# A change to a kernel

A Trainium2 kernel in Tile. Each change is traced through the code before it is run; then its result is given, and at the end why.

## The inputs

From the reference program:

~~~python
D_MODEL = 1024
BATCH = 1
SEQ = 512
DEPTH = 1
D_MIX = D_MODEL
D_NSA = D_MIX // 2
D_CONV = D_MIX - D_NSA
HEAD_DIM = 64
N_HEADS = D_NSA // HEAD_DIM
N_KV = 2
REP = N_HEADS // N_KV
KV_W = N_KV * HEAD_DIM
N_GATES = 3 * N_HEADS
D_IN = D_NSA + 6 * KV_W + N_GATES + 3 * D_CONV
L_CMP = 32
S_CMP = 16
L_SLC = 64
N_SEL = 16
WINDOW = 512
Q_BLOCK = 128
CMP_HIDDEN = 256
CONV_W = 3
D_FF = 2816
N_BUCKETS = 32
MAX_DIST = 128
RMS_EPS = 1e-6
NEG = -1e30
FORCE_BONUS = 1e4
kernel_name = "hybrid_nsa_shortconv_convffn_block"
_drawn_inputs = setup_inputs
def setup_inputs(seed: int = 0) -> dict:
    key = jax.random.key(seed)
    ks = jax.random.split(key, 20)
    def nrm(k, shape, scale):
        return jax.random.normal(k, shape, jnp.float32) * scale
    return {
        'x': nrm(ks[0], (BATCH, SEQ, D_MODEL), 1.0),
        'norm_mix_pre': 1.0 + nrm(ks[1], (DEPTH, D_MODEL), 0.05),
        'norm_mix_post': 1.0 + nrm(ks[2], (DEPTH, D_MODEL), 0.05),
        'norm_ffn_pre': 1.0 + nrm(ks[3], (DEPTH, D_MODEL), 0.05),
        'norm_ffn_post': 1.0 + nrm(ks[4], (DEPTH, D_MODEL), 0.05),
        'w_in': nrm(ks[5], (DEPTH, D_MODEL, D_IN), D_MODEL ** -0.5),
        'pe_cmp_k': nrm(ks[6], (DEPTH, L_CMP, HEAD_DIM), 0.5),
        'pe_cmp_v': nrm(ks[7], (DEPTH, L_CMP, HEAD_DIM), 0.5),
        'w_cmp_k1': nrm(ks[8], (DEPTH, L_CMP * HEAD_DIM, CMP_HIDDEN), (L_CMP * HEAD_DIM) ** -0.5),
        'w_cmp_k2': nrm(ks[9], (DEPTH, CMP_HIDDEN, HEAD_DIM), CMP_HIDDEN ** -0.5),
        'w_cmp_v1': nrm(ks[10], (DEPTH, L_CMP * HEAD_DIM, CMP_HIDDEN), (L_CMP * HEAD_DIM) ** -0.5),
        'w_cmp_v2': nrm(ks[11], (DEPTH, CMP_HIDDEN, HEAD_DIM), CMP_HIDDEN ** -0.5),
        'rel_bias': nrm(ks[12], (N_HEADS, N_BUCKETS), 0.5),
        'conv_mix_w': nrm(ks[13], (DEPTH, CONV_W, D_CONV), CONV_W ** -0.5),
        'w_out': nrm(ks[14], (DEPTH, D_MIX, D_MODEL), D_MIX ** -0.5),
        'w_ffn_up': nrm(ks[15], (DEPTH, D_MODEL, 2 * D_FF), D_MODEL ** -0.5),
        'ffn_conv_w': nrm(ks[16], (DEPTH, CONV_W, 2 * D_FF), CONV_W ** -0.5),
        'w_ffn_down': nrm(ks[17], (DEPTH, D_FF, D_MODEL), D_FF ** -0.5),
    }
def setup_inputs(seed=0):
    import zlib
    import numpy as np
    out = dict(_drawn_inputs(seed))
    spreads = {}
    factors = {'pe_cmp_k': 3.597}
    for name, (base, spread) in spreads.items():
        noise = np.random.default_rng([zlib.crc32(name.encode()), seed]).standard_normal(out[name].shape)
        drawn = base * np.exp(spread * noise) if base else spread * noise
        out[name] = jnp.asarray(drawn.astype(out[name].dtype))
    for name, factor in factors.items():
        out[name] = (out[name] * factor).astype(out[name].dtype)
    return out
~~~

## The kernel

This version passes the check below.

~~~python
import math
from contextlib import ExitStack
from itertools import chain
import numpy as np
import concourse.bass as bass
import concourse.tile as tile
from concourse import mybir
from concourse._compat import with_exitstack
from concourse.masks import make_identity
F32 = mybir.dt.float32
F32R = mybir.dt.float32r
AF = mybir.ActivationFunctionType
ALU = mybir.AluOpType
AX = mybir.AxisListType
S = 512
D = 1024
P = 128
NT = S // P
KT = D // P
HD = 64
NH = 8
NG = 2
NB = 32
NCMP = 31
DFF = 2816
NF = DFF // P
EPS = 1e-6
BIG = 1e30
TRV, OLD, PTAP = 3, 1, ()
CB = lambda m, s, p: s
CS = lambda n, i, g, bs: i > 0 and g == 1 and bs[0] == 0
FEXP, FIN = 1.0, 0.5
NWARM, NB1, PRB = 13, 8, 3
LOADS = "T0 w T1 T2 w T3 T4 T5 w v T6 T7 w w x0 x1 x2 x3 s0 w s1"
POOL_LO = {f"c1_{c}" for c in range(0, 8, 2)} | {"v1"}
T_TILES = 20
def f32(ap):
    return ap.bitcast(F32)
class Stream:
    def __init__(self, nc, raw, ring, items, loads=3, splits=2):
        self.nc, self.raw, self.ring, self.items = nc, raw, ring, items
        self.loads, self.splits = loads, splits
        self.raws, self.tiles = [], []
        self.at = 0
        self.pool_lo = set()
        self.other = {}
    def _load(self):
        n = len(self.raws)
        src, cols, name = self.items[n][:3]
        t = self.raw.tile([P, 1024], F32, tag="raw", name=f"raw_{name}")
        self.nc.sync.dma_start(t[:, :cols], src)
        self.raws.append(t)
    def _split(self):
        n = len(self.tiles)
        _, cols, name = self.items[n][:3]
        pool, tag, bufs = self.other.get(name, (self.ring, "ring", None))
        t = pool.tile([P, 2, 1024], F32R, tag=tag, bufs=bufs, name=f"w_{name}")
        self.nc.scalar.activation(t[:, 0, :cols], self.raws[n][:, :cols], AF.Copy)
        eng = self.nc.gpsimd if name in self.pool_lo else self.nc.vector
        eng.tensor_tensor(t[:, 1, :cols], self.raws[n][:, :cols], f32(t[:, 0, :cols]),
                                     op=ALU.subtract)
        self.tiles.append(t)
    def ahead(self, splits, loads):
        last = len(self.items)
        while len(self.tiles) < min(self.at + splits, last):
            while len(self.raws) <= len(self.tiles):
                self._load()
            self._split()
        while len(self.raws) < min(self.at + loads, last):
            self._load()
    def next(self, ahead=None):
        ahead = self.splits if ahead is None else ahead
        self.ahead(1, 1)
        t = self.tiles[self.at]
        self.at += 1
        self.ahead(ahead, ahead + self.loads)
        return t
@with_exitstack
def block_kernel(ctx: ExitStack, tc: tile.TileContext, a, out):
    nc = tc.nc
    MM = nc.tensor.matmul
    act = nc.scalar.activation
    const = ctx.enter_context(tc.tile_pool(name="const", bufs=1))
    rawp = ctx.enter_context(tc.tile_pool(name="rawp", bufs=3))
    ringp = ctx.enter_context(tc.tile_pool(name="ringp", bufs=4))
    hpool = ctx.enter_context(tc.tile_pool(name="hpool", bufs=1))
    ps = ctx.enter_context(tc.tile_pool(name="ps", bufs=1, space=bass.MemoryType.PSUM))
    dram = ctx.enter_context(tc.tile_pool(name="dram", bufs=1, space=bass.MemoryType.DRAM))
    def bank(tag, bufs, name):
        return ps.tile([P, 512], F32, tag=tag, bufs=bufs, name=name)
    mm_bank = lambda name: bank("mm", 3, name)
    sc_bank = lambda name: bank("sc", 2, name)
    pt_bank = lambda name: bank("pt", 2, name)
    o_bank = lambda name: bank("o", 1, name)
    def split(hi, lo, src):
        act(hi, src, AF.Copy)
        nc.vector.tensor_tensor(lo, src, f32(hi), op=ALU.subtract)
    VK = [0, 2, 5, KT]
    items = [(a["w_v"][:, 280 * VK[n]:280 * VK[n + 1]], 280 * (VK[n + 1] - VK[n]), f"v{n}") for n in range(3)]
    wt = lambda n, name: (a["w_t"][n].rearrange("p k c -> p (k c)"), 1024, name)
    c1 = lambda c: (a["w_c1"][c].rearrange("p l c -> p (l c)"), 1024, f"c1_{c}")
    items += [wt(2, "k0"), wt(3, "k1"), wt(4, "q0"), wt(5, "q1"), wt(0, "c0"), wt(1, "c1")]
    items += [c1(0), c1(1), wt(6, "q2"), c1(2), c1(3), wt(7, "q3")] + [c1(c) for c in range(4, 8)]
    items += [wt(n, f"t{n}") for n in range(8, T_TILES)]
    OK = [4, 5, 6, 7, 0, 1, 2, 3]
    items += [(a["w_o"][k * P:(k + 1) * P, :], 1024, f"o{k}") for k in OK]
    UP = [m + h * NF for m in range(NF) for h in range(2)]
    items += [(a["w_u"][m].rearrange("p k c -> p (k c)"), 1024, f"u{m}") for m in UP]
    items += [(a["w_d"][f * P:(f + 1) * P, :], 1024, f"d{f}") for f in range(NF)]
    W = Stream(nc, rawp, ringp, items)
    W.pool_lo |= POOL_LO
    def mm3(dst, wh, wl, xh, xl, first, last):
        MM(dst, wh, xh, start=first, stop=False)
        MM(dst, wh, xl, start=False, stop=False)
        MM(dst, wl, xh, start=False, stop=last)
    opool_cm = tc.tile_pool(name="opool", bufs=2)
    opool = opool_cm.__enter__()
    ph1_cm = tc.tile_pool(name="ph1", bufs=1)
    ph1 = ph1_cm.__enter__()
    def r16(name, dt=F32):
        return ph1.tile([P, 4096], dt, tag="r16", bufs=3, name=name)
    def t2(name):
        return ph1.tile([P, 520], F32, tag="t2", bufs=3, name=name)
    startup = tc.manual_schedule()
    startup.__enter__()
    first = const.tile([P, 1], F32, name="first")
    nc.vector.memset(first, 0.0)
    act(first, first, AF.Exp)
    gT = const.tile([P, KT], F32, name="gT")
    nc.sync.dma_start(gT, a["g_mix_pre"])
    xT = r16("xT").rearrange("p (k s) -> p k s", k=KT)
    xt = r16("xt").rearrange("p (t d) -> p t d", t=NT)
    oh = t2("oh")
    relT = const.tile([NB, NH], F32, name="relT")
    nc.sync.dma_start(oh[:NB, :S], a["onehot"])
    nc.sync.dma_start(relT, a["relT"])
    zero = ph1.tile([P, S], F32R, tag="pth", bufs=2, name="zero")
    nc.vector.memset(f32(zero), 0.0)
    wu = mm_bank("wu")
    for n in range(NWARM):
        MM(wu, zero[:, :P], zero, start=n == 0, stop=n == NWARM - 1)
        if n == NB1:
            pb = mm_bank("pb")
            MM(pb[:NH, :], relT, oh[:NB, :S], start=True, stop=True)
    vec = t2("vec")
    act(vec[:NH, :S], pb[:NH, :], AF.Copy, scale=-1.0)
    vbig = ph1.tile([NH, P], F32, tag="gz", bufs=1, name="vbig")
    nc.gpsimd.memset(vbig, BIG)
    vd = dram.tile([NH, 640], F32, name="vd")
    vrows = [dram.tile([P, 4 * 640], F32, name=f"vrows{n}") for n in range(2)]
    for what in LOADS.split():
        if what == "w":
            W.ahead(0, len(W.raws) + 1)
        elif what == "v":
            nc.sync.dma_start(vd[:, :S], vec[:NH, :S])
            nc.sync.dma_start(vd[:, S:], vbig)
        elif what[0] == "s":
            n = int(what[1])
            nc.sync.dma_start(vrows[n], bass.AP(tensor=vd.tensor, offset=vd.offset + n * 4 * 640,
                                                ap=[[0, P], [1, 4 * 640]]))
        elif what[0] == "T":
            k = int(what[1])
            nc.sync.dma_start(xT[:, k, :], a["xT"][k * P:(k + 1) * P, :])
        else:
            t = int(what[1])
            nc.sync.dma_start(xt[:, t, :], a["x"][t * P:(t + 1) * P, :])
    mhalf = const.tile([P, 1], F32, name="mhalf")
    nc.gpsimd.memset(mhalf, -0.5)
    ident = const.tile([P, P], F32, name="ident")
    make_identity(nc, ident)
    zc = [ph1.tile([P, NH, 32], F32, name=f"zc{n}") for n in range(2)]
    bd = ph1.tile([P, 2, 4, P], F32R, name="bd")
    for z in zc:
        nc.gpsimd.memset(z, 0.0)
    nc.gpsimd.memset(f32(bd), 0.0)
    G = const.tile([P, NT, 24], F32, name="G")
    KC = const.tile([P, 2, NG, 32], F32R, name="KC")
    VC = const.tile([P, NG, 2, HD], F32R, name="VC")
    def rstd_of(sa, sb, name):
        r = const.tile([P, 1], F32, tag="rstd", bufs=4, name=name)
        if sb is None:
            nc.gpsimd.tensor_scalar(r, sa, 1.0, EPS, op0=ALU.mult, op1=ALU.add)
        else:
            nc.gpsimd.tensor_scalar(r, sa, sb, EPS, op0=ALU.add, op1=ALU.add)
        nc.gpsimd.tensor_tensor(r, r, mhalf, op=ALU.pow)
        return r
    def stat(name):
        return const.tile([P, 2], F32, tag="stat", bufs=8, name=name)
    hT = hpool.tile([P, 2, KT, S], F32R, name="hT", tag="hT")
    def transposes(t, q, src, name):
        tr = pt_bank(f"tr_{name}_{t}_{q}")
        for k in range(4):
            nc.tensor.transpose(tr[:, k * P:(k + 1) * P],
                                src[:, (4 * q + k) * P:(4 * q + k + 1) * P], ident)
        return tr.rearrange("p (k c) -> p k c", k=4)
    def split_turned(dst, t, q, tr):
        split(dst[:, 0, 4 * q:4 * q + 4, t * P:(t + 1) * P], dst[:, 1, 4 * q:4 * q + 4, t * P:(t + 1) * P], tr)
    def transposed(dst, t, src, name):
        for q in range(2):
            split_turned(dst, t, q, transposes(t, q, src, name))
    V2 = ph1.tile([P, NT, 2, NG, 2, HD], F32R, name="V2")
    R = const.tile([P, 2, NT], F32, name="R")
    Rb = ph1.tile([P, S], F32, name="Rb")
    ones = ph1.tile([P, P], F32, tag="ptl", bufs=2, name="ones")
    nc.gpsimd.memset(ones, 1.0)
    pvs = [o_bank("pv0"), sc_bank("pv1"), sc_bank("pv2"), pt_bank("pv3")]
    wv = []
    for k in range(KT):
        act(hT[:, 0, k, :], xT[:, k, :], AF.Copy, scale=gT[:, k:k + 1])
        nc.vector.scalar_tensor_tensor(hT[:, 1, k, :], xT[:, k, :], gT[:, k:k + 1], f32(hT[:, 0, k, :]),
                                       op0=ALU.mult, op1=ALU.subtract)
        if k == 6:
            W.ahead(1, 1)
        if k in VK:
            wv.append(W.next(0))
        w, kk = wv[-1], k - VK[len(wv) - 1]
        mv = w[:, :, kk * 280:kk * 280 + 280]
        for t in range(NT):
            pv, tok = pvs[t][:, :280], slice(t * P, (t + 1) * P)
            MM(pv, hT[:, 0, k, tok], mv[:, 0], start=k == 0, stop=False)
            MM(pv, hT[:, 1, k, tok], mv[:, 0], start=False, stop=False)
            MM(pv, hT[:, 0, k, tok], mv[:, 1], start=False, stop=k == KT - 1)
    dgs = ph1.tile([P, S], F32, tag="pth", bufs=2, name="dgs")
    def square1(t):
        ss = stat(f"ss_{t}")
        act(xt[:, t, :], xt[:, t, :], AF.Square, scale=1.0 / 32.0, accum_out=ss[:, 0:1])
        nc.gpsimd.tensor_scalar(ss[:, 0:1], ss[:, 0:1], 1.0, EPS, op0=ALU.mult, op1=ALU.add)
        nc.gpsimd.tensor_tensor(R[:, 0, t:t + 1], ss[:, 0:1], mhalf, op=ALU.pow)
        nc.vector.tensor_scalar(dgs[:, t * P:(t + 1) * P], ident, R[:, 0, t:t + 1], None, op0=ALU.mult)
    def proj_steps(p, w, k0=0, k1=KT):
        for k in range(k0, k1):
            c = slice(k * P, (k + 1) * P)
            mm3(p, w[:, 0, c], w[:, 1, c], hT[:, 0, k, :], hT[:, 1, k, :], k == 0, k == KT - 1)
            yield
    def proj(name, ahead=None):
        p = mm_bank(f"pp_{name}")
        for _ in proj_steps(p, W.next(ahead)):
            pass
        return p
    W.ahead(2, 3)
    for t in range(NT):
        square1(t)
    W.ahead(3, 3)
    pk = [proj("k0", 0), proj("k1", 0)]
    pq = pt_bank("pp_q0")
    wq = W.next(0)
    W.ahead(1, 2)
    for _ in proj_steps(pq, wq, 0, PRB):
        pass
    prb = mm_bank("prb")
    MM(prb, ones, dgs, start=True, stop=True)
    act(Rb, prb, AF.Copy)
    for _ in proj_steps(pq, wq, PRB, KT):
        pass
    nc.vector.tensor_scalar(R[:, 1], R[:, 0], -1.0, None, op0=ALU.mult)
    U = r16("U").rearrange("p (h u) -> p h u", h=NH)
    for n, v in enumerate(vrows):
        nc.sync.dma_start(U[:, 4 * n:4 * n + 4, :], bass.AP(tensor=v.tensor, offset=v.offset + P - 1,
                                                            ap=[[4 * 640 - 1, P], [640, 4], [1, S]]))
    def v_out(t):
        pv = pvs[t]
        r = R[:, 0, t:t + 1]
        src = pv[:, :256].rearrange("p (b d) -> p b d", d=HD)
        v2 = V2[:, t].rearrange("p b g s d -> p (b g) s d")
        act(v2[:, :, 0, :], src, AF.Copy, scale=r)
        nc.vector.scalar_tensor_tensor(v2[:, :, 1, :], src, r, f32(v2[:, :, 0, :]), op0=ALU.mult, op1=ALU.subtract)
        e = const.tile([P, 24], F32, tag="ge", bufs=2, name=f"ge_{t}")
        act(e, pv[:, 256:280], AF.Exp, scale=R[:, 1, t:t + 1])
        nc.vector.tensor_scalar(e, e, 1.0, None, op0=ALU.add)
        nc.vector.reciprocal(G[:, t, :], e)
    startup.__exit__(None, None, None)
    convw = const.tile([P, 4, 3], F32, name="convw")
    ffnw = const.tile([P, 2 * NF, 3], F32, name="ffnw")
    peT = const.tile([P, 2, 16], F32, name="peT")
    nc.sync.dma_start(peT, a["pe"])
    nc.sync.dma_start(convw, a["conv_w"])
    nc.sync.dma_start(ffnw, a["ffn_w"])
    rmask = const.tile([P, 1], F32, name="rmask")
    nc.gpsimd.memset(rmask, 1.0)
    nc.gpsimd.memset(rmask[:NCMP], 0.0)
    def normed(p, name):
        t = t2(name)[:, :S]
        nc.vector.tensor_tensor(t, p, Rb, op=ALU.mult)
        return t
    KK = r16("KK", F32R).rearrange("p (g s j b c) -> p g s j b c", g=NG, s=2, j=NT, b=2)
    for b in range(2):
        t = normed(pk[b], f"kt{b}")
        for g in range(NG):
            own = slice(g * HD, (g + 1) * HD)
            oth = slice((1 - g) * HD, (2 - g) * HD)
            src = t[own, :].rearrange("p (j c) -> p j c", j=NT)
            split(KK[own, g, 0, :, b, :], KK[own, g, 1, :, b, :], src)
            nc.sync.dma_start(f32(KK[oth, g, :, :, b, :]), f32(KK[own, g, :, :, b, :]))
    for t in range(NT):
        v_out(t)
    Q2 = r16("Q2", F32R).rearrange("p (h t) -> p h t", h=NH)
    def queries(qa, p):
        p = normed(p, f"qt{qa}")
        for e in range(2):
            own = slice(e * HD, (e + 1) * HD)
            oth = slice((1 - e) * HD, (2 - e) * HD)
            h = 2 * qa + e
            act(Q2[own, h, :], p[own, :], AF.Copy, scale=-0.125)
            nc.vector.scalar_tensor_tensor(Q2[oth, h, :], p[own, :], -0.125, f32(Q2[own, h, :]),
                                           op0=ALU.mult, op1=ALU.subtract)
    queries(0, pq)
    queries(1, proj("q1"))
    X = opool.tile([P, 16, 2, 2, NG, 32], F32R, tag="o16", name="X")
    nc.vector.memset(f32(X[:, :, :, :, :, NCMP:]), 0.0)
    def blocks(kv, p):
        p = normed(p, f"ct{kv}")
        for lh in range(2):
            x32 = ph1.tile([P, 8, NG, 32], F32, tag="t2", bufs=3, name=f"x32_{kv}_{lh}")
            for lp in range(2):
                for g in range(NG):
                    src = p[g * HD:(g + 1) * HD, :]
                    v = bass.AP(tensor=src.tensor, offset=src.offset + lp + 16 * lh,
                                ap=[src.ap[0], [2, 8], [16, NCMP]])
                    pev = peT[lp * HD:(lp + 1) * HD, kv, lh * 8:lh * 8 + 8]
                    nc.vector.tensor_tensor(
                        x32[lp * HD:(lp + 1) * HD, :, g, :NCMP], v,
                        pev[:, :, None].to_broadcast([HD, 8, NCMP]), op=ALU.add)
            ls = slice(lh * 8, lh * 8 + 8)
            split(X[:, ls, kv, 0, :, :NCMP], X[:, ls, kv, 1, :, :NCMP], x32[:, :, :, :NCMP])
    phs = {}
    def hidden_steps(c):
        if c == 0:
            phs[0] = mm_bank("ph")
        w = W.next()
        for l in range(2):
            l2 = 2 * c + l
            for kv in range(2):
                xs = X[:, l2, kv].rearrange("p s g n -> p (s g n)")
                for s in range(2):
                    cc = slice(l * 512 + kv * 256, l * 512 + kv * 256 + 256)
                    MM(phs[0][:, kv * 256:kv * 256 + 256], xs, w[:, s, cc],
                       start=l2 == 0 and kv == 0 and s == 0, stop=l2 == 15 and kv == 1 and s == 1)
            yield
    def second_layer():
        w2 = ph1.tile([P, 2, 2, HD], F32, tag="gz", bufs=1, name="w2")
        nc.sync.dma_start(w2, a["w_c2"])
        ph = phs[0]
        g1 = t2("g1")
        act(g1[:HD, :S], ph[HD:, :], AF.Copy)
        nc.vector.tensor_tensor(g1[:HD, :S], ph[:HD, :], g1[:HD, :S], op=ALU.add)
        act(g1[:HD, :S], g1[:HD, :S], AF.Gelu_apprx_tanh)
        pg = pt_bank("pg")
        for n in range(4):
            nc.tensor.transpose(pg[:, n * HD:(n + 1) * HD], g1[:HD, n * P:(n + 1) * P], ident[:HD, :HD])
        GT = ph1.tile([P, 2, HD], F32, tag="t2", bufs=3, name="GT")
        GV = ph1.tile([P, 2, NG, 4, 32], F32, tag="t2", bufs=3, name="GV")
        pgv = pg[:, :256].rearrange("p (v f c) -> p v f c", v=2, f=2)
        nc.vector.tensor_copy(GT, pgv[:, 0])
        for g in range(NG):
            nc.vector.tensor_copy(GV[:, :, g], pgv[:, 1, :, None, 32 * g:32 * g + 32].to_broadcast([P, 2, 4, 32]))
        pc = pt_bank("pc")
        for hf in range(2):
            MM(pc[:HD, :HD], w2[:, hf, 0, :], GT[:, hf, :], start=hf == 0, stop=hf == 1)
        split(KC[:HD, 0], KC[:HD, 1], pc[:HD, :HD].rearrange("p (g n) -> p g n", g=NG))
        nc.sync.dma_start(f32(KC[HD:]), f32(KC[:HD]))
        for g in range(NG):
            pvc = pt_bank(f"pvc{g}")
            for hf in range(2):
                MM(pvc[:, :HD], GV[:, hf, g].rearrange("p r n -> p (r n)"), w2[:, hf, 1, :],
                   start=hf == 0, stop=hf == 1)
            split(VC[:, g, 0, :], VC[:, g, 1, :], pvc[:, :HD])
    def pre_steps():
        for kv in range(2):
            p = mm_bank(f"pp_c{kv}")
            yield from proj_steps(p, W.next())
            blocks(kv, p)
        yield from hidden_steps(0)
        yield from hidden_steps(1)
        for qa in (2, 3):
            p = mm_bank(f"pp_q{qa}")
            yield from proj_steps(p, W.next())
            queries(qa, p)
            if qa == 2:
                yield from hidden_steps(2)
                yield from hidden_steps(3)
        for c in range(4, 8):
            yield from hidden_steps(c)
        second_layer()
        yield
    oTc = opool.tile([P, 2, 4, S], F32R, tag="o16", name="oTc")
    oTn = opool.tile([P, 2, 4, S], F32R, tag="o16", name="oTn")
    def conv_steps():
        for c in range(4):
            pcg = mm_bank(f"pcg{c}")
            yield from proj_steps(pcg, W.next())
            z = t2(f"cz{c}")
            nc.vector.tensor_tensor(z[:, 2:S + 2], pcg, Rb, op=ALU.mult)
            nc.gpsimd.memset(z[:, :2], 0.0)
            pxt = mm_bank(f"pxt{c}")
            yield from proj_steps(pxt, W.next())
            nc.vector.tensor_tensor(z[:, 2:S + 2], pxt, z[:, 2:S + 2], op=ALU.mult)
            nc.gpsimd.tensor_tensor(z[:, 2:S + 2], z[:, 2:S + 2], Rb, op=ALU.mult)
            t = t2(f"ct{c}")
            nc.gpsimd.tensor_scalar(t[:, :S], z[:, 2:S + 2], convw[:, c, 2:3], 1.0, op0=ALU.mult, op1=ALU.mult)
            for tap in (1, 0):
                (nc.gpsimd if tap in PTAP else nc.vector).scalar_tensor_tensor(t[:, :S], z[:, tap:S + tap], convw[:, c, tap:tap + 1], t[:, :S],
                                               op0=ALU.mult, op1=ALU.add)
            nc.gpsimd.tensor_tensor(t[:, :S], t[:, :S], Rb, op=ALU.mult)
            pbg = mm_bank(f"pbg{c}")
            yield from proj_steps(pbg, W.next())
            nc.vector.tensor_tensor(t[:, :S], pbg, t[:, :S], op=ALU.mult)
            split(oTc[:, 0, c, :], oTc[:, 1, c, :], t[:, :S])
    filler = chain(pre_steps(), conv_steps())
    def fill(n):
        for _ in range(n):
            next(filler, None)
    zs = {}
    pcs = {}
    def compressed_scores(i, h0, h1):
        if i not in pcs:
            pcs[i] = CB(mm_bank, sc_bank, pt_bank)(f"pcs{i}")
        pcv = pcs[i].rearrange("p (h s n) -> p h s n", h=NH, s=2)
        for h in range(h0, h1):
            MM(pcv[:, h], Q2[:, h, i * P:(i + 1) * P], KC[:, :, h // 4, :],
               start=True, stop=True)
    def compressed_softmax(i):
        nv = 8 * i + 7
        z = zs[i] = zc[i % 2]
        if i < 2:
            nc.gpsimd.memset(z[:, :, nv:], 0.0)
        pcv = pcs[i].rearrange("p (h s n) -> p h s n", h=NH, s=2)
        zv = z[:, :, :nv]
        u0 = 384 - P * i + 31
        uv = U[:, :, u0:u0 + 16 * (nv - 1) + 1:16]
        nc.vector.tensor_tensor(zv, pcv[:, :, 0, :nv], uv, op=ALU.add)
        nc.vector.tensor_tensor(zv, pcv[:, :, 1, :nv], zv, op=ALU.add)
        m = const.tile([P, NH], F32, tag="cm", bufs=2, name=f"cm{i}")
        nc.vector.tensor_reduce(m, zv, axis=AX.X, op=ALU.min)
        nc.vector.tensor_tensor(zv, zv, m[:, :, None].to_broadcast([P, NH, nv]), op=ALU.subtract)
        act(zv, zv, AF.Exp, scale=-1.0)
        sm = const.tile([P, NH], F32, tag="csm", bufs=2, name=f"csm{i}")
        nc.vector.tensor_reduce(sm, zv, axis=AX.X, op=ALU.add)
        nc.vector.reciprocal(sm, sm)
        gv = G[:, i, :].rearrange("p (h b) -> p h b", b=3)[:, :, 0]
        nc.vector.tensor_tensor(sm, sm, gv, op=ALU.mult)
        if i == 0:
            nc.vector.tensor_scalar(sm, sm, rmask, None, op0=ALU.mult)
        nc.vector.tensor_tensor(zv, zv, sm[:, :, None].to_broadcast([P, NH, nv]), op=ALU.mult)
    class Part:
        def __init__(self, i, g, bs):
            self.i, self.g, self.bs, self.n = i, g, bs, f"{i}{g}{bs[0]}"
            self.p, self.nk = {}, P * (i + 1)
            nb = len(bs)
            self.sums = const.tile([P, 4, nb], F32, tag=f"sums{nb}", bufs=2, name=f"sums{self.n}")
            self.mins = const.tile([P, 4, nb], F32, tag=f"mins{nb}", bufs=2, name=f"mins{self.n}")
        def score(self, r):
            i, g, nk = self.i, self.g, self.nk
            h = 4 * g + r
            q = Q2[:, h, i * P:(i + 1) * P]
            sc = sc_bank(f"sc{self.n}{r}")
            p = self.p[r] = ph1.tile([P, S], F32, tag="P", bufs=8, name=f"P{self.n}{r}")
            n = nk * len(self.bs)
            for s in range(2):
                k = KK[:, g, s, :i + 1, self.bs[0], :] if i else KK[:, g, s, 0].rearrange("p b c -> p (b c)")
                MM(sc[:, :n], q, k, start=s == 0, stop=s == 1)
            for b in range(len(self.bs)):
                v = p[:, b * nk:(b + 1) * nk]
                m = self.mins[:, r, b:b + 1]
                nc.vector.tensor_tensor_reduce(v, sc[:, b * nk:(b + 1) * nk], U[:, h, 384 - P * i:S], 1.0, 3e38,
                                               ALU.add, ALU.min, m)
                act(v, v, AF.Exp, bias=m, scale=-1.0, accum_out=self.sums[:, r, b:b + 1])
        def scale(self, r0=0, r1=4):
            i, g, nk, bs = self.i, self.g, self.nk, self.bs
            sums = self.sums[:, r0:r1]
            nc.vector.reciprocal(sums, sums)
            gv = G[:, i, 12 * g:12 * g + 12].rearrange("p (r b) -> p r b", b=3)
            nc.vector.tensor_tensor(sums, sums, gv[:, r0:r1, 1 + bs[0]:2 + bs[-1]], op=ALU.mult)
            for r in range(r0, r1):
                for b in range(len(bs)):
                    v = self.p[r][:, b * nk:(b + 1) * nk]
                    nc.gpsimd.tensor_scalar(v, v, self.sums[:, r, b:b + 1], 1.0, op0=ALU.mult, op1=ALU.mult)
        def chunks(self):
            return [(b, j) for b in range(len(self.bs)) for j in range(self.i + 1)]
        def turn(self, b, j):
            tr = pt_bank(f"tr{self.n}{b}{j}")
            c0 = b * self.nk + j * P
            for r in range(4):
                nc.tensor.transpose(tr[:, r * P:(r + 1) * P], self.p[r][:, c0:c0 + P], ident)
            pth = ph1.tile([P, S], F32R, tag="pth", bufs=2, name=f"pth{self.n}{b}{j}")
            ptl = ph1.tile([P, S], F32R, tag="ptl", bufs=2, name=f"ptl{self.n}{b}{j}")
            split(pth, ptl, tr)
            return pth, ptl
        def pv(self, o, b, j, pt, first, last):
            v = V2[:, j, self.bs[b], self.g].rearrange("p s d -> p (s d)")
            MM(o, v, pt[0], start=first, stop=False)
            MM(o, v, pt[1], start=False, stop=last)
    def compressed_turn(i, g):
        tr = pt_bank(f"trc{i}{g}")
        nc.tensor.transpose(tr[:, :P], zs[i][:, 4 * g:4 * g + 4, :].rearrange("p r n -> p (r n)"), ident)
        zt = ph1.tile([P, 2, P], F32R, tag="gz", bufs=1, name=f"zt{i}{g}")
        split(zt[:, 0, :], zt[:, 1, :], tr[:, :P])
        for r in range(4):
            rows = slice(32 * r, 32 * r + 32)
            nc.sync.dma_start(f32(bd[rows, :, r, :]), f32(zt[rows]))
    def compressed_pv(o, g):
        vc = VC[:, g].rearrange("p s d -> p (s d)")
        for s in range(2):
            MM(o, vc, bd[:, s].rearrange("p r c -> p (r c)"), start=False, stop=s == 1)
    def finish(o, i, g):
        tok = slice(i * P, (i + 1) * P)
        t = t2(f"olo{i}{g}")
        act(t[:HD, :S], o[HD:, :], AF.Copy)
        ov = o[:HD, :].rearrange("p (k e c) -> p k e c", e=2, c=P)
        tv = t[:HD, :S].rearrange("p (k e c) -> p k e c", e=2, c=P)
        f = ph1.tile([P, 2, P], F32, tag="gz", bufs=1, name=f"fin{i}{g}")
        for e in range(2):
            nc.vector.tensor_tensor(f[e * HD:(e + 1) * HD], ov[:, :, e, :], tv[:, :, e, :], op=ALU.add)
        split(oTn[:, 0, 2 * g:2 * g + 2, tok], oTn[:, 1, 2 * g:2 * g + 2, tok], f)
    parts = []
    for i in range(NT - 1, -1, -1):
        for g in range(NG):
            parts += [(i, g, (0, 1))] if i == 0 else [(i, g, (0,)), (i, g, (1,))]
    nsteps = len(parts)
    PRE1, PRE2 = 8 * 4 + 2 * 4, 8 + 1
    cur = Part(*parts[0])
    for r in range(4):
        cur.score(r)
        if r % 2:
            cur.scale(r - 1, r + 1)
    o = None
    done = 0
    for n, (i, g, bs) in enumerate(parts):
        nxt = Part(*parts[n + 1]) if n + 1 < nsteps else None
        first, last = bs[0] == 0, bs[-1] == 1
        if n < 2:
            want = (PRE1, PRE1 + PRE2)[n]
        else:
            want = PRE1 + PRE2 + int(96 * ((n - 1) / (nsteps - 2)) ** FEXP)
        inner = int((want - done) * FIN) if n != 1 else 0
        fill(want - done - inner)
        done = want
        if n == 1:
            compressed_scores(i, 0, NH)
            compressed_softmax(i)
        if first:
            o = o_bank(f"o{i}{g}")
        if OLD and last and g == 1 and i:
            compressed_scores(i - 1, 0, NH)
            compressed_softmax(i - 1)
        todo = cur.chunks()
        pend = None
        for m in range(max(4, len(todo))):
            if nxt and m < 4:
                nxt.score(m)
                if not OLD and CS(n, i, g, bs):
                    compressed_scores(i - 1, 2 * m, 2 * m + 2)
                    if m == 3:
                        compressed_softmax(i - 1)
                if m % 2:
                    nxt.scale(m - 1, m + 1)
            if m < len(todo):
                pt = cur.turn(*todo[m])
                if m == 0 and (first if n > 1 else last):
                    compressed_turn(i, g)
            else:
                pt = None
            fill(inner * (m + 1) // 4 - inner * m // 4 if m < 4 else 0)
            if pend:
                cur.pv(o, *pend[0], pend[1], first and pend[0] == todo[0], False)
            pend = (todo[m], pt) if pt else None
        if pend:
            cur.pv(o, *pend[0], pend[1], first and pend[0] == todo[0], False)
        if last:
            compressed_pv(o, g)
            finish(o, i, g)
        cur = nxt
    fill(1000)
    ph1_cm.__exit__(None, None, None)
    late = ctx.enter_context(tc.tile_pool(name="late", bufs=1, reuse_waits="tile", side="right"))
    x1 = late.tile([P, NT, D], F32, name="x1")
    h2T = hpool.tile([P, 2, KT, S], F32R, tag="hT", name="h2T")
    LAST_O, LAST = 4, 3
    def token_major(w_tiles, ys, acts, on_half, on_tile, order):
        for t in range(NT):
            for hf in range(2):
                for w, k in zip(w_tiles, order):
                    one(ys[t, hf], acts, w, k, t, hf, False, k == order[-1])
                on_half(t, hf)
            on_tile(t)
    def one(y, acts, w, k, t, hf, first, last):
        oh_, ol_ = acts(k, t)
        cs = slice(hf * 512, (hf + 1) * 512)
        MM(y, oh_, w[:, 0, cs], start=first, stop=False)
        MM(y, ol_, w[:, 0, cs], start=False, stop=False)
        MM(y, oh_, w[:, 1, cs], start=False, stop=last)
    with tc.tile_pool(name="ph2", bufs=1, reuse_waits="tile") as ph2:
        g1t = ph2.tile([P, D], F32, name="g1t")
        g2t = ph2.tile([P, D], F32, name="g2t")
        nc.sync.dma_start(g1t, a["g_mix_post"].broadcast_to([P, D]))
        nc.sync.dma_start(g2t, a["g_ffn_pre"].broadcast_to([P, D]))
        nc.sync.dma_start(x1, a["x"].rearrange("(t p) d -> p t d", p=P))
        for k in OK[-LAST_O:]:
            W.other[f"o{k}"] = (ph2, "wl", LAST_O)
        def oacts(k, t):
            o_ = oTn if k < 4 else oTc
            tok = slice(t * P, (t + 1) * P)
            return o_[:, 0, k % 4, tok], o_[:, 1, k % 4, tok]
        banks = {(0, 0): pt_bank, (0, 1): pt_bank, (1, 0): mm_bank, (1, 1): mm_bank,
                 (2, 0): mm_bank, (2, 1): o_bank, (3, 0): sc_bank, (3, 1): sc_bank}
        sweep = [(1, 0), (1, 1), (2, 0), (3, 0), (3, 1), (0, 0), (0, 1), (2, 1)]
        ys = {th: banks[th](f"y{th[0]}{th[1]}") for th in sweep}
        for n, k in enumerate(OK[:-LAST_O]):
            w = W.next()
            for th in sweep:
                one(ys[th], oacts, w, k, *th, n == 0, False)
        ssq, tts = {}, {}
        def half_done(t, hf):
            if hf == 0:
                ssq[t] = stat(f"ssy{t}")
                tts[t] = ph2.tile([P, D], F32, tag="tt", bufs=3, name=f"tt{t}")
            cs = slice(hf * 512, (hf + 1) * 512)
            junk = ph2.tile([P, S], F32, tag="junk", bufs=2, name=f"jk{t}{hf}")
            act(junk, ys[t, hf], AF.Square, scale=1.0 / 32.0, accum_out=ssq[t][:, hf:hf + 1])
            nc.vector.tensor_tensor(tts[t][:, cs], ys[t, hf], g1t[:, cs], op=ALU.mult)
            if TRV == 0 and hf == 0 and t >= 2:
                transposed(h2T, t - 2, tts[t - 2], "h2")
            if TRV == 1 and hf == 1 and t in (1, 2):
                transposed(h2T, t - 1, tts[t - 1], "h2")
            if TRV == 2 and hf == 0 and t in (2, 3):
                transposed(h2T, t - 2, tts[t - 2], "h2")
        def tile_done(t):
            r = rstd_of(ssq[t][:, 0:1], ssq[t][:, 1:2], f"rsy{t}")
            s2 = stat(f"ss2_{t}")
            for hf in range(2):
                cs = slice(hf * 512, (hf + 1) * 512)
                nc.vector.scalar_tensor_tensor(x1[:, t, cs], tts[t][:, cs], r, x1[:, t, cs],
                                               op0=ALU.mult, op1=ALU.add)
                act(tts[t][:, cs], x1[:, t, cs], AF.Square, scale=1.0 / 32.0, accum_out=s2[:, hf:hf + 1])
            if TRV == 3 and t in (1, 2):
                transposed(h2T, t - 1, tts[t - 1], "h2")
            r = rstd_of(s2[:, 0:1], s2[:, 1:2], f"rs2_{t}")
            nc.vector.scalar_tensor_tensor(tts[t], x1[:, t, :], r, g2t, op0=ALU.mult, op1=ALU.mult)
        W.ahead(LAST_O + 2, LAST_O + 3)
        wl = [W.next(2) for _ in range(LAST_O)]
        token_major(wl, ys, oacts, half_done, tile_done, OK[-LAST_O:])
        def up_mm(pu, w, cols):
            for k in range(KT):
                c = slice(k * P, (k + 1) * P)
                mm3(pu[:, cols], w[:, 0, c], w[:, 1, c], h2T[:, 0, k, cols], h2T[:, 1, k, cols],
                    k == 0, k == KT - 1)
        early = []
        W.ahead(3, 6)
        for n in range(3):
            w = W.next(3 - n)
            pu = mm_bank(f"pu{n}")
            up_mm(pu, w, slice(0, 256))
            early.append((w, pu))
            if n:
                transposed(h2T, n + 1, tts[n + 1], "h2")
        for w, pu in early:
            up_mm(pu, w, slice(256, 512))
    opool_cm.__exit__(None, None, None)
    ph3 = ctx.enter_context(tc.tile_pool(name="ph3", bufs=1, reuse_waits="tile"))
    aT = ph3.tile([P, NF, 2, S], F32R, name="aT")
    def cv(name):
        return ph3.tile([P, S], F32, tag="cv", bufs=6, name=name)
    def up_conv(m, pu):
        t = cv(f"cv{m}")
        act(t, pu, AF.Copy, scale=ffnw[:, m, 2:3])
        nc.vector.scalar_tensor_tensor(t[:, 1:], pu[:, :S - 1], ffnw[:, m, 1:2], t[:, 1:], op0=ALU.mult, op1=ALU.add)
        nc.vector.scalar_tensor_tensor(t[:, 2:], pu[:, :S - 2], ffnw[:, m, 0:1], t[:, 2:], op0=ALU.mult, op1=ALU.add)
        return t
    ts = {}
    for n, m in enumerate(UP):
        if n < len(early):
            pu = early[n][1]
        else:
            w = W.next()
            pu = mm_bank(f"pu{n}")
            up_mm(pu, w, slice(0, S))
        ts[m] = up_conv(m, pu)
        if m >= NF:
            f = m - NF
            tg, tu = ts[f], ts[m]
            act(tg, tg, AF.Gelu_apprx_tanh)
            nc.vector.tensor_tensor(tg, tg, tu, op=ALU.mult)
            split(aT[:, f, 0, :], aT[:, f, 1, :], tg)
    def dacts(f, t):
        tok = slice(t * P, (t + 1) * P)
        return aT[:, f, 0, tok], aT[:, f, 1, tok]
    banks = {(0, 0): pt_bank, (0, 1): pt_bank, (1, 0): o_bank, (1, 1): sc_bank,
             (2, 0): sc_bank, (2, 1): mm_bank, (3, 0): mm_bank, (3, 1): mm_bank}
    ys = {th: banks[th](f"z{th[0]}{th[1]}") for th in banks}
    for f in range(NF - LAST):
        w = W.next()
        for th in banks:
            one(ys[th], dacts, w, f, *th, f == 0, False)
    gpo = ph3.tile([P, D], F32, name="gpo")
    nc.sync.dma_start(gpo, a["g_ffn_post"].broadcast_to([P, D]))
    fin = {}
    def half_done(t, hf):
        if hf == 0:
            fin[t] = stat(f"ssz{t}")
        junk, tt = cv(f"jz{t}{hf}"), cv(f"tz{t}{hf}")
        act(junk, ys[t, hf], AF.Square, scale=1.0 / 32.0, accum_out=fin[t][:, hf:hf + 1])
        nc.vector.tensor_tensor(tt, ys[t, hf], gpo[:, hf * 512:(hf + 1) * 512], op=ALU.mult)
        fin[t, hf] = tt
    def tile_done(t):
        r = rstd_of(fin[t][:, 0:1], fin[t][:, 1:2], f"rsz{t}")
        for hf in range(2):
            cs = slice(hf * 512, (hf + 1) * 512)
            nc.vector.scalar_tensor_tensor(fin[t, hf], fin[t, hf], r, x1[:, t, cs], op0=ALU.mult, op1=ALU.add)
            nc.sync.dma_start(out[t * P:(t + 1) * P, cs], fin[t, hf])
    wl = [W.next(1) for _ in range(LAST)]
    token_major(wl, ys, dacts, half_done, tile_done, list(range(NF - LAST, NF)))
def _bucket_onehot():
    d = np.arange(S)
    df = np.maximum(d, 1).astype(np.float32)
    large = 16 + (np.log(df / np.float32(16)) / np.float32(math.log(8.0)) * np.float32(16)).astype(np.int32)
    bucket = np.where(d < 16, d, np.minimum(large, NB - 1))
    m = np.zeros((NB, S), np.float32)
    m[bucket, S - 1 - d] = 1.0
    return m
def _layout(i):
    w = i["w_in"][0]
    def cols(c0, n=P):
        return w[:, c0:c0 + n].reshape(KT, P, n).transpose(1, 0, 2)
    order = [512, 640, 768, 1024] + [P * q for q in range(4)]
    for c in range(4):
        order += [1816 + P * c, 2328 + P * c, 1304 + P * c]
    w_v = np.concatenate([cols(896), cols(1152, 152)], axis=2).reshape(P, KT * 280)
    c1 = np.stack([i["w_cmp_k1"][0].reshape(16, P, 256), i["w_cmp_v1"][0].reshape(16, P, 256)], axis=2)
    c2 = np.stack([i["w_cmp_k2"][0].reshape(2, P, HD), i["w_cmp_v2"][0].reshape(2, P, HD)], axis=2)
    pe = np.stack([i["pe_cmp_k"][0].reshape(16, P).T, i["pe_cmp_v"][0].reshape(16, P).T], axis=1)
    arrays = {
        "x": i["x"][0],
        "xT": i["x"][0].T,
        "g_mix_pre": i["norm_mix_pre"][0].reshape(KT, P).T, "g_mix_post": i["norm_mix_post"],
        "g_ffn_pre": i["norm_ffn_pre"], "g_ffn_post": i["norm_ffn_post"],
        "w_t": np.stack([cols(c) for c in order]),
        "w_v": w_v,
        "w_c1": c1.reshape(8, 2, P, 512).transpose(0, 2, 1, 3),
        "w_c2": c2.transpose(1, 0, 2, 3),
        "pe": pe,
        "relT": i["rel_bias"].T,
        "onehot": _bucket_onehot(),
        "conv_w": i["conv_mix_w"][0].reshape(3, 4, P).transpose(2, 1, 0),
        "ffn_w": i["ffn_conv_w"][0].reshape(3, 2 * NF, P).transpose(2, 1, 0),
        "w_o": i["w_out"][0],
        "w_u": i["w_ffn_up"][0].reshape(KT, P, 2 * NF, P).transpose(2, 1, 0, 3),
        "w_d": i["w_ffn_down"][0],
    }
    return {k: np.ascontiguousarray(v) for k, v in arrays.items()}
def kernel(**inputs):
    import concourse.bacc as bacc
    from concourse.bass_utils import run_bass_kernel_spmd
    arrays = _layout({k: np.asarray(v) for k, v in inputs.items()})
    nc = bacc.Bacc("TRN2", target_bir_lowering=False, num_devices=1)
    a = {k: nc.dram_tensor(f"in_{k}", v.shape, mybir.dt.from_np(v.dtype), kind="ExternalInput").ap()
         for k, v in arrays.items()}
    out = nc.dram_tensor("out_0", (S, D), F32, kind="ExternalOutput").ap()
    with tile.TileContext(nc) as tc:
        block_kernel(tc, a, out)
    r = run_bass_kernel_spmd(nc, [{f"in_{k}": v for k, v in arrays.items()}], core_ids=[0])
    return r.results[0]["out_0"].reshape(1, S, D)
~~~

## The check

Each version is built for the chip and then run in the instruction-level simulator with its race detector on. The run must end, and the outputs must be finite and agree with the reference within bounds. A version can fail by a data race, a semaphore race, a deadlock, NaN or inf, wrong values, a read of memory that it has not written, or a refusal by the build. The simulator fills memory that was never written with NaN and refuses most reads of bytes that still belong to an earlier tile. Tile gives a tile its slot at its first write; tiles of one tag take their slots in the order in which the code first writes them, while other ready work may be reordered; a deadlock over slots is found when the kernel is built.

## Change 1, to the kernel above

~~~diff
--- before.py
+++ after.py
@@ -30,8 +30,8 @@
 CB = lambda m, s, p: s
 CS = lambda n, i, g, bs: i > 0 and g == 1 and bs[0] == 0
 FEXP, FIN = 1.0, 0.5
-NWARM, NB1, PRB = 13, 8, 3
-LOADS = "T0 w T1 T2 w T3 T4 T5 w v T6 T7 w w x0 x1 x2 x3 s0 w s1"
+NWARM, NB1, PRB = 13, 3, 3
+LOADS = "T0 w T1 T2 w T3 T4 T5 w T6 T7", "x0 x1 v x2 x3 s0", "s1"
 POOL_LO = {f"c1_{c}" for c in range(0, 8, 2)} | {"v1"}
 T_TILES = 20
 def f32(ap):
@@ -139,16 +139,12 @@
     wu = mm_bank("wu")
     for n in range(NWARM):
         MM(wu, zero[:, :P], zero, start=n == 0, stop=n == NWARM - 1)
-        if n == NB1:
-            pb = mm_bank("pb")
-            MM(pb[:NH, :], relT, oh[:NB, :S], start=True, stop=True)
     vec = t2("vec")
-    act(vec[:NH, :S], pb[:NH, :], AF.Copy, scale=-1.0)
     vbig = ph1.tile([NH, P], F32, tag="gz", bufs=1, name="vbig")
     nc.gpsimd.memset(vbig, BIG)
     vd = dram.tile([NH, 640], F32, name="vd")
     vrows = [dram.tile([P, 4 * 640], F32, name=f"vrows{n}") for n in range(2)]
-    for what in LOADS.split():
+    def load(what):
         if what == "w":
             W.ahead(0, len(W.raws) + 1)
         elif what == "v":
@@ -164,6 +160,8 @@
         else:
             t = int(what[1])
             nc.sync.dma_start(xt[:, t, :], a["x"][t * P:(t + 1) * P, :])
+    for what in LOADS[0].split():
+        load(what)
     mhalf = const.tile([P, 1], F32, name="mhalf")
     nc.gpsimd.memset(mhalf, -0.5)
     ident = const.tile([P, P], F32, name="ident")
@@ -209,6 +207,12 @@
         act(hT[:, 0, k, :], xT[:, k, :], AF.Copy, scale=gT[:, k:k + 1])
         nc.vector.scalar_tensor_tensor(hT[:, 1, k, :], xT[:, k, :], gT[:, k:k + 1], f32(hT[:, 0, k, :]),
                                        op0=ALU.mult, op1=ALU.subtract)
+        if k == NB1:
+            pb = mm_bank("pb")
+            MM(pb[:NH, :], relT, oh[:NB, :S], start=True, stop=True)
+            act(vec[:NH, :S], pb[:NH, :], AF.Copy, scale=-1.0)
+            for what in LOADS[1].split():
+                load(what)
         if k == 6:
             W.ahead(1, 1)
         if k in VK:
@@ -221,6 +225,8 @@
             MM(pv, hT[:, 1, k, tok], mv[:, 0], start=False, stop=False)
             MM(pv, hT[:, 0, k, tok], mv[:, 1], start=False, stop=k == KT - 1)
     dgs = ph1.tile([P, S], F32, tag="pth", bufs=2, name="dgs")
+    for what in LOADS[2].split():
+        load(what)
     def square1(t):
         ss = stat(f"ss_{t}")
         act(xt[:, t, :], xt[:, t, :], AF.Square, scale=1.0 / 32.0, accum_out=ss[:, 0:1])
~~~

### Trace

1. The hunks in order.
 - Constants: `NB1` goes from 8 to 3. `LOADS` becomes a tuple of three strings, and the number of `w` entries falls from six to three.
 - Warm-up: the `pb` matmul and the ACT copy into `vec` leave this place. Tags `mm` and `t2`.
 - The load loop becomes `def load(what)`. It touches `xT`, `xt`, `vd`, `vrows` and tag `raw`.
 - `LOADS[0]` is issued where the loop stood.
 - In the k loop, at `k == NB1`, `pb`, `vec` and `LOADS[1]` are issued.
 - After the k loop, `LOADS[2]` issues `s1` into `vrows[1]`.

2. Do the three strings cover every old transfer? `LOADS[0]` is T0 w T1 T2 w T3 T4 T5 w T6 T7, so all eight xT rows and three raw tiles. `LOADS[1]` is x0 x1 v x2 x3 s0. `LOADS[2]` is s1. Only three `w` are missing, and these must come from `W`. `LOADS.split()` no longer occurs anywhere.

3. Stream counts, by hand. After `LOADS[0]`: raws = 3, tiles = 0, at = 0, since `W.ahead(0, len(W.raws) + 1)` adds one load each time and no split.
 - k = 0: `W.next(0)` runs `ahead(1, 1)` and splits v0. at = 1, then `ahead(0, 3)` needs raws = 4 and loads k0. `rawp` has 3 slots, so this takes raw v0's slot, whose readers (the ACT copy and the subtraction) are already in the code.
 - k = 2: v1 is split (ACT, then gpsimd, as v1 is in `POOL_LO`). at = 2, raws = 5, taking v1's slot.
 - k = 5: v2 is split, at = 3, raws = 6.
 - k = 6: `W.ahead(1, 1)` needs tiles = 4 and splits k0, which was loaded at k = 0.
 Before the change, raws was already 6 at this point and at = 3. The state from here on is identical.

4. Ring slots after that, 4 of them: v0, v1, v2, k0. `W.ahead(2, 3)` splits k1 into v0's slot, whose last reader is the k = 1 matmuls. `W.ahead(3, 3)` splits q0 into v1's slot, last read at k = 4. Both lie earlier in the code. Then `proj("k0", 0)` gives at = 4 and raws = 7, and so on as before. Every needed split precedes its use.

5. Can the sync queue block for ever? Its order is now T0 … T7, raw k0, raw k1, then x0 x1, both v transfers, x2 x3, s0, raw q0, s1. Raw k0 waits for v0's split, which needs the first `w`, issued ahead of it. Raw k1 waits for v1's gpsimd subtraction, which needs the second `w` and the ACT copy. Raw q0 waits for v2's split, needing the third `w`. The v transfer waits for `vec`, which comes from ACT after `pb`. Each wait points backward in code order, so no cycle forms even with the startup emitted in code order. The old list had raw k0 waiting on the queue in front of T-independent loads; that wait is now shorter.

6. Could PE and ACT wait on each other at k = 3? ACT: hT copy for k = 3, then the copy from `pb`. PE: k = 2 matmuls, `pb`, then k = 3 matmuls. `pb` needs `relT` and `oh`, issued on sync before `LOADS[0]`. The k = 2 matmuls need hT of k = 2 and the split of v1, both in front of the `vec` copy on ACT. No cycle.

7. PSUM. Does `pb` now disturb an open accumulation group? At k = 3 four groups are open: `pv0` in tag `o`, `pv1` and `pv2` in `sc`, `pv3` in `pt`. `pb` is in tag `mm`, another bank; banks are 3 + 2 + 2 + 1 = 8. The Trainium skill's PSUM page states that a starting matmul clears bits only in its own 2 KiB bank over the quadrants written. `start=True` of `pb` therefore touches none of the four. ACT reads `pb`'s bank while PE writes others, which the same page allows.

8. `mm` rotation: `wu`, `pb`, `pp_k0`, then `pp_k1` in `wu`'s slot and `prb` in `pb`'s. No `mm` tile is first written between `wu` and `pb`, and `pb`'s only reader, the `vec` copy, precedes `prb`. The order is unchanged.

9. Tag `t2`, 3 slots: `oh` is written first, `vec` second (now at k = 3), `kt0` third, `kt1` fourth in `oh`'s slot. No t2 tile is written in between. `oh` is last read by the `pb` matmul, so it stays live until then. `r16`: `xT` at T0, `xt` at x0 inside k = 3, `U` later; same order. `vbig` in `gz` is memset before the v transfer, and the next `gz` tile, `w2`, comes far later.

10. Names. The old loop rebound `n`, `k` and `t` in the kernel body. Inside `load` they are locals, so the call at `k == NB1` leaves the outer `k` at 3, and `w, kk = wv[-1], k - VK[...]` gives 3 − 2 = 1, right for v1. `vec`, `vd`, `vrows`, `xT` and `xt` exist before the first call and are not rebound.

11. DRAM chain. Writers of `vd`: `vd[:, :S]` from `vec` and `vd[:, S:]` from `vbig`, both under `v`. s0 reads the flat range 0 to 2560 and s1 reads 2560 to 5120, both after `v` in the code. Is there now a hazard in s0 following v more closely? The Trainium skill's DMA page says one queue does not order two DMAs, so a completion wait is required. Tile derives it from `vd.tensor`, which the hand-built access pattern carries; distance played no part in that wait. `U[:, 4:8]` reads `vrows[1]` after `W.ahead`, the squares and the projections, all later in the code than s1, through `v.tensor` likewise.

12. `xt` readers: `square1(t)` runs after the k loop, and x0 to x3 are issued at k = 3. Each row is therefore written before its ACT read, and the `dgs` and `R` values are the same. `dgs` still follows `zero` as second `pth` tile. `pb`'s operands are fp32 as before, so the bias values do not change. No tile grows, so space is unchanged.

13. Weighing: no count, slot order or bank changes in a harmful way. The riskiest new access is the s1 read of `vd` with the `U` load behind it. It is closed by `bass.AP(tensor=vd.tensor, ...)` and `bass.AP(tensor=v.tensor, ...)`, traced after their writers. The next riskiest, `pb` amid open groups, is closed by `mm_bank("pb")`. The forecast is a pass.

Verdict before the run: it passes the check (chance of passing: 91 in 100).

### Result

The version passed the check.

## Why change 1 passed

A near version deadlocked:

~~~text
DeadlockException: Deadlock detected!
Tile raw_c1_216 (needed by I-217, InstDMACopy from kernel.py::51) is waiting for a slot of tag 'raw' of pool 'rawp' (bufs=3); all of that tag's slots are held by raw_c0_214, raw_q0_210, raw_q1_212.
Tile w2_901 (needed by I-902, InstDMACopy from kernel.py::347) is waiting for a slot of tag 'gz' of pool 'ph1' (bufs=1); all of that tag's slots are held by vbig_108.
If the tiles on a line above must be live at the same time, raise bufs= for their tag or give some of them another tag.
  line 763, in kernel: with tile.TileContext(nc) as tc:
~~~

From that version to this one:

~~~diff
--- before.py
+++ after.py
@@ -32,5 +32,5 @@
 FEXP, FIN = 1.0, 0.5
 NWARM, NB1, PRB = 13, 3, 3
-LOADS = "T0 w T1 T2 w T3 T4 T5 w T6 T7", "w w x0 x1 v x2 x3 s0", "w s1"
+LOADS = "T0 w T1 T2 w T3 T4 T5 w T6 T7", "x0 x1 v x2 x3 s0", "s1"
 POOL_LO = {f"c1_{c}" for c in range(0, 8, 2)} | {"v1"}
 T_TILES = 20
~~~

The place most easily broken is the sync queue at `k == NB1`: a raw-tile load placed ahead of `x0` must get its slot without needing a square of `xt`. `load("w")` calls `W.ahead(0, len(W.raws) + 1)`, and `ahead` loads up to `self.at + loads`. So `w` means one load only while `at` is 0. This version's strings keep `w` in `LOADS[0]`, where `at` is 0, and `W.next(0)` issues the rest.

In the near version, `w w` ran with `at` = 2 and 5 raws. The first `w` went to 8 (q0, q1, c0) and the second to 11 (c1 and two more), all ahead of `x0`. Raw c1, the ninth tile of 3 slots, needs q0's split. That split is in `W.ahead(3, 3)`, on ACT behind `square1`, which reads `xt`, whose loads stand on sync behind c1. The startup part is under `tc.manual_schedule()`, and its order closes the cycle. The message names exactly c1 waiting on c0, q0 and q1. `vbig` likely stays held because the `v` transfer is stuck behind c1 too.

Here only raw k0 and raw k1 wait for a slot ahead of `x0`, needing the splits of v0 and v1, which stand before the squares. The rule comes from the code and the message.

On a chip. No chip run of this version is shown, and a pass in the simulator leaves that open.

The trace in hindsight. The forecast was right. Steps 3 and 5 decided it: raws of 3, 4, 5, 6 recount correctly, and of the raw loads that wait for a slot the sync order puts only raw k0 and raw k1 ahead of `x0`, both freed by splits in front of the squares. Step 3's "adds one load each time" holds because `at` is 0 there; the trace did not note that condition. Step 5's "that wait is now shorter" is a guess, not run. Step 13 ranked the s1 read and `pb` as riskiest and passed over the slot and queue order that broke the near version, although step 5 had closed it. The pass settles the DRAM ordering doubt in the simulator only.

To carry over. When a prefetch call is moved past the first consumption of its stream, recount how many tiles its target formula, here `self.at + loads`, now requests, and check whether a load waiting for a slot stands on the queue ahead of data that the freeing instruction's engine needs first.
